# A change to a kernel

A Trainium2 kernel in Tile for eight cores. Each change is traced through the code before it is run; then its result is given, and at the end why.

## The inputs

From the reference program:

~~~python
D_MODEL = 1024
BATCH = 1
SEQ = 512
DEPTH = 2
GRID_W = 64
CTX_LEN = 256
HEAD_DIM = 64
MIX_W = D_MODEL
POOL_W = MIX_W // 4
POOL_WINDOWS = (2, 4, 8, 16)
POOL_GW = POOL_W // len(POOL_WINDOWS)
ATT_W = MIX_W // 2
ATT_HEADS = ATT_W // HEAD_DIM
ATT_KV_HEADS = max(1, ATT_HEADS // 4)
ATT_GROUP = ATT_HEADS // ATT_KV_HEADS
ATT_KV_W = ATT_KV_HEADS * HEAD_DIM
WINDOW = 128
ATT_BLOCK = 128
HG_VW = MIX_W - POOL_W - ATT_W
HG_HEADS = HG_VW // HEAD_DIM
HG_DK = HEAD_DIM
HG_DV = HEAD_DIM
HG_KW = HG_HEADS * HG_DK
HG_CHUNK = 64
IN_SIZES = (POOL_W, ATT_W, ATT_KV_W, ATT_KV_W, HG_KW, HG_KW, HG_KW, HG_VW, HG_VW)
IN_W = sum(IN_SIZES)
D_FF = 4 * D_MODEL
ROPE_BASE = 10000.0
EPS = 1e-6
NEG_BIG = -1e30
kernel_name = "hybrid_pool_swa_hgrn2_prefix_dit"
_drawn_inputs = setup_float32
def setup_float32(seed: int = 0) -> dict:
    key = jax.random.key(0)
    ks = jax.random.split(key, 20)
    nrm = lambda k, shape, s: jax.random.normal(k, shape, jnp.float32) * s
    return {
        'x': nrm(ks[0], (BATCH, SEQ, D_MODEL), 1.0),
        'c': nrm(ks[1], (BATCH, D_MODEL), 1.0),
        'ctx': nrm(ks[2], (BATCH, CTX_LEN, D_MODEL), 1.0),
        'c_ctx': nrm(ks[3], (D_MODEL,), 1.0),
        'w_ada': nrm(ks[4], (DEPTH, D_MODEL, 6 * D_MODEL), D_MODEL ** -0.5),
        'b_ada': nrm(ks[5], (DEPTH, 6 * D_MODEL), 0.02),
        'norm1_w': 1.0 + nrm(ks[6], (DEPTH, D_MODEL), 0.1),
        'w_in': nrm(ks[7], (DEPTH, D_MODEL, IN_W), D_MODEL ** -0.5),
        'pool_w': nrm(ks[8], (DEPTH, len(POOL_WINDOWS), POOL_GW, POOL_GW), POOL_GW ** -0.5),
        'pool_scale': 1.0 + nrm(ks[9], (DEPTH, POOL_W), 0.1),
        'attn_sink': nrm(ks[10], (DEPTH, ATT_HEADS), 0.5),
        'hg_lower': nrm(ks[11], (DEPTH, 2, HG_KW), 0.5),
        'hg_norm_w': 1.0 + nrm(ks[12], (DEPTH, HG_DV), 0.1),
        'w_out': nrm(ks[13], (DEPTH, MIX_W, D_MODEL), MIX_W ** -0.5),
        'norm2_w': 1.0 + nrm(ks[14], (DEPTH, D_MODEL), 0.1),
        'w_mlp1': nrm(ks[15], (DEPTH, D_MODEL, D_FF), D_MODEL ** -0.5),
        'w_mlp2': nrm(ks[16], (DEPTH, D_FF, D_MODEL), D_FF ** -0.5),
        'final_norm_w': 1.0 + nrm(ks[17], (D_MODEL,), 0.1),
    }
def setup_float32(seed=0):
    import zlib
    import numpy as np
    out = dict(_drawn_inputs(seed))
    spreads = {}
    factors = {'attn_sink': 8.0, 'hg_lower': 8.0}
    for name, (base, spread) in spreads.items():
        noise = np.random.default_rng([zlib.crc32(name.encode()), seed]).standard_normal(out[name].shape)
        drawn = base * np.exp(spread * noise) if base else spread * noise
        out[name] = __import__('jax').numpy.asarray(drawn.astype(out[name].dtype))
    for name, factor in factors.items():
        out[name] = (out[name] * factor).astype(out[name].dtype)
    return out
def setup_inputs():
    return {k: jnp.asarray(v).astype(jnp.bfloat16) for k, v in setup_float32(0).items()}
~~~

## The kernel

This version passes the check below. Parts that the changes do not touch are left out, as marked.

~~~python
from concourse import mybir, bass
import numpy as np
import ml_dtypes
AF = mybir.ActivationFunctionType
ALU = mybir.AluOpType
AX = mybir.AxisListType
BF = mybir.dt.bfloat16
F32 = mybir.dt.float32
U16 = mybir.dt.uint16
G8 = [list(range(8))]
ALL = ("core_a", "core_b", "hbm")
EPS = 1e-6
CH = 32
BIG = 1e36
def input_shard_spec():
    return {
        "x": (None, ALL, None),
        "ctx": (None, ALL, None),
        "w_ada": (None, None, ALL),
        "b_ada": (None, ALL),
        "w_mlp1": (None, None, ALL),
        "w_mlp2": (None, ALL, None),
        "attn_sink": (None, ALL),
        "hg_lower": (None, None, ("core_a", "core_b")),
        "pool_scale": (None, ALL),
    }
# ... lines 27 to 78 left out
def _mask_consts():
    s = np.arange(128)[:, None]
    t = np.arange(128)[None, :]
    same = s // CH == t // CH
    return np.stack([same & (s <= t), same & (s >= t)], 1).astype(np.uint16).reshape(128, 256)
# ... lines 84 to 99 left out
def kernel(tc, ins, outs):
# ... lines 101 to 104 left out
    class Seq:
        def __init__(self, eng, key):
            self.eng, self.key = eng, key
        def __getattr__(self, name):
            f = getattr(self.eng, name)
            def call(*a, **k):
                r = f(*a, **k)
                if track["on"]:
                    prev = track.get(self.key)
                    if prev is not None:
                        tc.add_manual_dep(r.ins, prev.ins.name, mybir.DependencyInfo(mybir.DependencyClass.NoSync, mybir.DependencyReason.SCHED_ONLY), reason="order")
                    track[self.key] = r
                return r
            return call
    act, dve, pe = Seq(nc.scalar, "act"), Seq(nc.vector, "dve"), Seq(nc.tensor, "pe")
    act.preload_act_table_set("natural_log_exp_and_others")
    with tc.sbuf_pool(name="sb", bufs=1) as sb, tc.psum_pool(name="ps", bufs=1) as ps:
        cnt = [0]
        inlayer = [None]
        def T(shape, dt=BF, name="t", tag=None, bufs=None):
            cnt[0] += 1
            if tag is None:
                if inlayer[0] is None:
                    tag = "%s_%d" % (name, cnt[0])
                else:
                    base = name if name != "t" else "%s_%s_%s" % (name, "x".join(map(str, shape)), "f" if dt == F32 else "b")
                    n = inlayer[0].get(base, 0)
                    inlayer[0][base] = n + 1
                    tag = "%s_%d" % (base, n)
            return sb.tile(shape, dt, name=tag if inlayer[0] is None else "%s_%d" % (name, cnt[0]), tag=tag, bufs=bufs)
        def P1():
            return ps.tile([128, 512], F32, name="p1", tag="p1", bufs=2)
        def PT1():
            return ps.tile([128, 512], F32, name="pt", tag="pt", bufs=1)
        def PJ():
            return ps.tile([128, 512], F32, name="pj", tag="pj", bufs=2)
        def P2():
            return ps.tile([128, 1024], F32, name="p2", tag="p2", bufs=1)
        junk = ps.tile([128, 512], F32, name="junk", tag="junk", bufs=1)
        def dep(a, b):
            tc.add_manual_dep(a.ins, b.ins.name, mybir.DependencyInfo(mybir.DependencyClass.Sync, mybir.DependencyReason.DATA), reason="paced")
        def fill(n):
            for _ in range(n):
                pe.matmul(junk[:], lhsT=ident, rhs=cb[:, 0:512], start=True, stop=True)
        def warm(n, after, src=None):
            if track["on"]:
                return
            with tc.high_priority(offset=-3000):
                for _ in range(n):
                    r = cb[:, 0:512] if src is None else src
                    m = pe.matmul(junk[:, 0:r.shape[1]], lhsT=ident, rhs=r, start=True, stop=True)
                    dep(m, after)
        gate_inst = [None]
        def ld(out, in_):
            i = nc.sync.dma_start(out=out, in_=in_)
            if gate_inst[0] is not None:
                dep(i, gate_inst[0])
        wada0 = T([128, 8, 768], name="wada", tag="wada")
        def ld_wada(w, l, j):
            ld(w[:, :, j * 256:(j + 1) * 256], ins["w_ada"][l, :, j * 256:(j + 1) * 256].rearrange("(k p) c -> p k c", p=128))
# ... lines 165 to 179 left out
        def C(n):
            return cb[:, off[n][0]:off[n][0] + off[n][1]]
# ... lines 182 to 186 left out
        VT = T([128, 44], F32)
        def load_ada1():
            w = T([128, 8, 768], name="wada", tag="wada")
            for j in range(3):
                ld_wada(w, 1, j)
            wada.append(w)
        Wqk, Wn, Wg, Wo, W1, W2 = [], [], [], [], [], []
        sinkT, plw, vecs_in = [], [], []
        def col(l, o, n):
            return ins["w_in"][l][:, bass.ds(o, n)].rearrange("(k p) c -> p k c", p=128)
        def load_qk(l):
            a = T([128, 8, 128], name="wqk", tag="wqk")
            ld(a[:, :, 0:64], col(l, pid * 64 + 256, 64))
            ld(a[:, :, 64:128], col(l, (pid // 4) * 64 + 768, 64))
            Wqk.append(a)
        def load_in(l):
            wi = ins["w_in"][l]
            if l == 1:
                load_qk(l)
            b = T([128, 8, 352], name="wn", tag="wn")
            for i, (o, n) in enumerate(((1024, 64), (1280, 64), (1536, 64))):
                ld(b[:, :, i * 64:(i + 1) * 64], col(l, (pid // 2) * 64 + o, 64))
            ld(b[:, :, 192:224], col(l, pid * 32 + 1792, 32))
            ld(b[:, :, 224:288], col(l, (pid // 4) * 64 + 896, 64))
            ld(b[:, :, 288:352], col(l, (pid // 2) * 64, 64))
            Wn.append(b)
# ... lines 213 to 230 left out
        def prep(l, after):
            sc, h = vecs_in[l]
            f = sinkT[l][0]
            dep(dve.tensor_copy(f[0:32, 2:3], sc[:]), after)
            dep(dve.tensor_copy(f[:, 3:4], h[:]), after)
        def load_out(l):
            o = T([128, 8, 1024], name="wo", tag="wo")
            wo = ins["w_out"][l]
            ld(o[0:64], wo[256:768, :].rearrange("(r p) c -> p r c", p=64))
            ld(o[64:96], wo[768:1024, :].rearrange("(r p) c -> p r c", p=32))
            ld(o[96:128], wo[0:256, :].rearrange("(r p) c -> p r c", p=32))
            Wo.append(o)
        def load_mlp(l):
            a = T([128, 8, 512], name="w1", tag="w1")
            ld(a[:], ins["w_mlp1"][l].rearrange("(k p) c -> p k c", p=128))
            b = T([128, 4, 1024], name="w2", tag="w2")
            ld(b[:], ins["w_mlp2"][l].rearrange("(k p) c -> p k c", p=128))
            W1.append(a), W2.append(b)
# ... lines 249 to 255 left out
        def load_consts():
            ld(cb[:], cb_d[:, :])
            ld(cf[:], cf_d[:, :])
            ld(mk[:].rearrange("p a b -> p (a b)"), mk_d[:, :])
            ld(bd[:].rearrange("p a b -> p (a b)"), bd_d[bass.ds(pid // 2, 1), :, :].rearrange("g p f -> (g p) f"))
            ld(hl[:].rearrange("p a b c -> p (a b c)"), ins["hg_lower"][:, :, :].rearrange("a b c -> (a b c)")[None, :].to_broadcast([128, 256]))
        load_qk(0)
        ld_wada(wada0, 0, 2)
        AT = T([128, 2, 6, 128], name="AT")
# ... lines 265 to 273 left out
        with tc.collective(replica_groups=G8, shared_outs=shared, sems=28) as cc:
            sems = list(cc.sems)
            def bcast(dst, src, **kw):
                s = sems.pop()
                inc = cc.remote_dma_broadcast_einops(dst, src, remote_sem=s, **kw)
                return lambda: cc.wait_inc(s, inc, acquire=[dst])
            def AG(dst, src):
                return bcast(dst, src, repeat="R p f -> S p R f")
            def AGT2(dst, src):
                ws = [bcast(dst[:, 4 * i:4 * i + 4].rearrange("p k (r t) -> p k r t", r=8), src[:, 4 * i:4 * i + 4], repeat="R p k t -> S p k R t") for i in range(2)]
                return lambda: [w() for w in ws]
            def AGT(dst, src):
                return bcast(dst[:].rearrange("p k (r t) -> p k r t", r=8), src[:], repeat="R p k t -> S p k R t")
            def sigm(r, z, tmp):
                act.activation(tmp, z, AF.Exp, scale=-1.0)
                act.activation(tmp, tmp, AF.Ln, bias=1.0)
                act.activation(r, tmp, AF.Exp, scale=-1.0)
# ... lines 291 to 293 left out
            def silu_c():
                vp = P1()
                pe.matmul(vp[:, 0:16], lhsT=Vc[:], rhs=ident[0:16, 0:16], start=True, stop=True)
                dve.tensor_scalar(cz[:], vp[:, 0:16], -43.0, None, ALU.max)
                sigm(ct[:], cz[:], ct[:])
                dve.tensor_tensor(sil[:].rearrange("p a b -> p (a b)"), cz[:], ct[:], ALU.mult)
            def vecs():
                vp = P1()
                pe.matmul(vp[:, 0:44], lhsT=Vn[:], rhs=ident[0:44, 0:44], start=True, stop=True)
                dve.tensor_copy(VT[:], vp[:, 0:44])
            bT = [VT[:, 0:6], VT[:, 6:12]]
            nw = [[VT[:, 12 + 8 * l:20 + 8 * l], VT[:, 28 + 8 * l:36 + 8 * l]] for l in range(2)]
            def ada_mm(l, p, js, after=None):
                for j in js:
                    for k in range(8):
                        m = pe.matmul(p[:, j * 2:(j + 1) * 2], lhsT=wada[l][:, k, j * 128:(j + 1) * 128], rhs=sil[:, :, k], start=(k == 0), stop=(k == 7))
                        if after is not None:
                            dep(m, after)
            def ada(l, p=None):
                if p is None:
                    p = P1()
                    ada_mm(l, p, range(6))
                m = T([128, 6, 2], name="mT")
                r = dve.tensor_tensor(m[:], p[:, 0:12].rearrange("p (j c) -> p j c", c=2), bT[l][:, :, None].to_broadcast([128, 6, 2]), ALU.add)
                w = AG(mallT[l][:], m[:].rearrange("p j c -> p (j c)"))
                return w, r
            def ada_post(l):
                m = mallT[l][:].rearrange("p r (j c) -> p (r j) c", c=2)
                r = {}
                for i in range(2):
                    A = T([128, 8, 2], F32)
                    B = T([128, 8, 2], F32)
                    dve.scalar_tensor_tensor(A[:], m[:, (3 * i + 1) * 8:(3 * i + 2) * 8, :], 1.0, nw[l][i][:, :, None].to_broadcast([128, 8, 2]), ALU.add, ALU.mult)
                    dve.tensor_copy(B[:], m[:, 3 * i * 8:(3 * i + 1) * 8, :])
                    r["A%d" % i], r["B%d" % i] = A, B
                return r
            def ada_gate(l, r, i, after=None):
# ... lines 331 to 336 left out
                for hf in range(2):
                    p = PJ()
                    for k in range(4):
                        m = pe.matmul(p[0:96, k * 128:(k + 1) * 128], lhsT=gm[:, hf * 4 + k, :], rhs=ident, start=True, stop=True)
# ... lines 341 to 351 left out
            def diag_rstd(a, b):
                act.activation(st[a:b, 5:6], st[a:b, 4:5], AF.Ln, bias=epst[a:b])
                act.activation(st[a:b, 6:7], st[a:b, 5:6], AF.Exp, scale=-0.5)
                act.activation(dg[a:b, a:b], ident[a:b, a:b], AF.Identity, scale=st[a:b, 6:7])
            def rstd_fin(a, b, n=3):
                dve.reduce_sum(st[a:b, 4:5], st[a:b, 0:n], axis=AX.X)
                diag_rstd(a, b)
            def modL(dst, A, B):
                px, py = PJ(), PJ()
                h = T([128, 8, 64], name="hown")
                at = {0: (px, 0), 1: (px, 1), 4: (px, 2), 5: (px, 3), 2: (py, 0), 3: (py, 1), 6: (py, 2), 7: (py, 3)}
# ... lines 363 to 377 left out
            def modT(a, b, A, B, c, after=None):
                n = b - a
                p = P1() if after is None else PT1()
                h = T([128, 8, n], name="hown")
                for k in range(8):
# ... lines 383 to 395 left out
            CHK = ((0, 512), (512, 768), (768, 1024))
            def resid(p, a, b, G, last=False, chk=CHK, after=None):
                for i, (c0, c1) in enumerate(chk):
                    cs = slice(c0, c1)
                    ty = T([96, 512], F32, name="ty", tag="ty%d" % (i % 2))
                    tv = ty[a:b, 0:c1 - c0]
                    ti = dve.tensor_tensor(tv, p[i], G[a:b, cs], ALU.mult)
                    if after is not None:
                        dep(ti, after)
                    dve.tensor_tensor(xr[a:b, cs], xr[a:b, cs], tv, ALU.add)
                    if not last:
                        pool_e.tensor_copy(xn[a:b, cs], xr[a:b, cs])
                    act.activation(tv, xr[a:b, cs], AF.Square, scale=1.0 / 32, accum_out=st[a:b, i:i + 1])
            act.activation(xn[:], xb[:], AF.Square, scale=1.0 / 32, accum_out=st[:, 4:5])
            silu_c()
            diag_rstd(0, 96)
            raw_l = modT(0, 64, None, None, 0)
            wl = AGT(hTl[0], raw_l)
            vecs()
            adp = P1()
            ada_mm(0, adp, range(6))
            dve.tensor_copy(xr[:], xb[:])
            w, gate_inst[0] = ada(0, adp)
            warm(9, gate_inst[0], wada[0][:, 0, 0:512])
            load_in(0)
            load_consts()
            load_g(0)
            gate_inst[0] = None
            w()
            mods = [ada_post(0), None]
            md = mods[0]
            wl()
            def modk(x, k, c):
                if k % 3 == 2 and c == 0:
                    return act.activation(x, x, AF.Identity, scale=md["A0"][:, k, c:c + 1], bias=md["B0"][:, k, c:c + 1])
                return dve.tensor_scalar(x, x, md["A0"][:, k, c:c + 1], md["B0"][:, k, c:c + 1], ALU.mult, ALU.add)
            for k in range(8):
                mi = modk(hTl[0][:, k, :], k, 0)
                if k == 0:
                    m0 = mi
            mcs = []
            raw_c = modT(64, 96, None, None, 1, m0)
            wc = AGT(hTc[0], raw_c)
            wc()
            for k in range(8):
                mcs.append(modk(hTc[0][:, k, :], k, 1))
            own_l = T([128, 8, 64])
            own_c = T([128, 8, 32])
            for o, rw, c in ((own_l, raw_l, 0), (own_c, raw_c, 1)):
                n = 64 if c == 0 else 32
                pool_e.tensor_tensor(o[:], rw[:], md["A0"][:, :, c:c + 1].to_broadcast([128, 8, n]), ALU.mult)
                pool_e.tensor_tensor(o[:], o[:], md["B0"][:, :, c:c + 1].to_broadcast([128, 8, n]), ALU.add)
            def qk_lat(l):
                qkl = P1()
                for k in range(8):
                    mm = pe.matmul(qkl[:], lhsT=Wqk[l][:, k, :], rhs=hTl[0][:, k, :], start=(k == 0), stop=(k == 7))
                    if k == 0:
                        gate_inst[0] = mm
                sv, inlayer[0] = inlayer[0], None
                if l == 0:
                    load_out(0)
                load_mlp(l)
                if l == 0:
                    load_ada1()
                gate_inst[0] = None
                inlayer[0] = sv
                qb = T([128, 512], name="qb")
                qbi = act.copy(qb[:], qkl[:])
                rp = P1()
                pe.matmul(rp[:], lhsT=C("rot"), rhs=qb[:], start=True, stop=True)
                t1 = T([128, 512])
                t2 = T([128, 512])
                dve.tensor_tensor(t1[:], qb[:], C("cos"), ALU.mult)
                dve.tensor_tensor(t2[:], rp[:], C("sin"), ALU.mult)
                qT = T([64, 512], name="qT")
                kT = T([64, 512], name="kT")
                dve.tensor_tensor(qT[:], t1[0:64], t2[0:64], ALU.add)
                kTi = dve.tensor_tensor(kT[:], t1[64:128], t2[64:128], ALU.add)
                return qT, kT, kTi, mm
            def lower_bound(after):
                lb = T([128, 2, 64], F32, name="lb", tag="lb")
                oml = T([128, 2, 64], F32, name="oml", tag="oml")
                dep(dve.tensor_tensor(lb[:], hl[:, 1], hl[:, 0], ALU.subtract), after)
                dve.tensor_scalar(lb[:], lb[:], -43.0, None, ALU.max)
                sigm(lb[:], lb[:], oml[:])
                dve.tensor_scalar(oml[:], lb[:], -1.0, 1.0, ALU.mult, ALU.add)
                return lb, oml
            nextl = {}
            for l in range(2):
                inlayer[0] = nextl
                nextl = {}
                ctxq = l == 0
                nt = 96 if ctxq else 64
                md = mods[l]
                def gates(l=l, md=md, nt=nt, ctxq=ctxq):
                    gp = PJ()
                    for m in range(2):
                        for k in range(8):
                            pe.matmul(gp[:, m * 96:m * 96 + 64], lhsT=Wg[l][:, k, m * 128:(m + 1) * 128], rhs=own_l[:, k, :], start=(k == 0), stop=(k == 7))
                        if ctxq:
                            for k in range(8):
                                pe.matmul(gp[:, m * 96 + 64:m * 96 + 96], lhsT=Wg[l][:, k, m * 128:(m + 1) * 128], rhs=own_c[:, k, :], start=(k == 0), stop=(k == 7))
                    gz = T([128, 2, nt], F32, name="gz")
                    gr = T([128, 2, nt], F32, name="gr")
                    gs = T([128, 8, nt], name="gs")
                    dve.tensor_scalar(gz[:], gp[:, 0:192].rearrange("p (m t) -> p m t", m=2)[:, :, 0:nt], -43.0, None, ALU.max)
                    sigm(gr[:], gz[:], gr[:])
                    dve.scalar_tensor_tensor(gz[:], gz[:], sinkT[l][0][:, 3:4], gr[:], ALU.mult, ALU.mult)
                    for r in range(8):
                        q = (r % 4) * 32
                        pool_e.tensor_copy(gs[64:96, r, :], gz[q:q + 32, r // 4, :])
                    return gs
                if l == 1:
                    gs = gs_next
                HL, HC = hTl[0], hTc[0]
                qT, kT, kTi, qmm = qk_next if l == 1 else qk_lat(0)
                zc = T([128, 6, 192], F32, name="zc", tag="x8")
                nat = T([128, 6, 160], name="nat")
                def proj_tile(ti):
                    p = PJ()[:]
                    for k in range(8):
                        if ti < 2:
                            lh = HC[:, k, ti * 128:(ti + 1) * 128]
                        else:
                            lh = HL[:, k, (ti - 2) * 128:(ti - 1) * 128]
                        pe.matmul(p[:, 0:352], lhsT=lh, rhs=Wn[l][:, k, :], start=(k == 0), stop=(k == 7))
                    dve.tensor_scalar(zc[:, ti, :], p[:, 0:192], -43.0, None, ALU.max)
                    act.copy(nat[:, ti, :], p[:, 192:352])
                sg = T([128, 6, 192], F32, name="sg", tag="x4b")
                tmp = T([128, 6, 192], F32, name="tmp", tag="x4c")
                hq = T([128, 6, 64], name="hq")
                kk = T([128, 6, 128], name="kk")
                qt = T([128, 6, 2, 64], name="qt")
                kt = T([128, 6, 2, 64], name="kt")
                vb = T([128, 6, 4, 32], name="vb")
                ZT = T([128, 6, 2, 128], name="ZT")
                Hs = T([128, 48], F32, name="Hs")
                U = T([128, 32, 24], F32, name="U", tag="x2")
                if l == 1:
                    gg = T([128, 6, 128], F32, name="gg")
                    lb, oml = lbs
                gsgn = -1.0 if l == 0 else 1.0
                rslot = {0: 0, 1: 16, 2: 8}
                last_k = [None]
                def hg_group(g, mcs=()):
                    sl = slice(2 * g, 2 * g + 2)
                    nw = 2 if l == 0 or g == 0 else 0
                    act.activation(tmp[:, sl], zc[:, sl], AF.Exp, scale=-1.0)
                    act.activation(tmp[:, sl], tmp[:, sl], AF.Ln, bias=1.0)
                    act.activation(sg[:, sl], tmp[:, sl], AF.Exp, scale=-1.0)
                    pool_e.tensor_tensor(hq[:, sl], zc[:, sl, 0:64], sg[:, sl, 0:64], ALU.mult)
                    if l == 0:
                        pool_e.tensor_scalar(kk[:, sl], sg[:, sl, 64:192], -1.0, 1.0, ALU.mult, ALU.add)
                        gsrc = tmp[:, sl, 64:192]
                    else:
                        fv = sg[:, sl, 64:192]
                        bc = lambda a: a[:].rearrange("p a b -> p (a b)")[:, None, :].to_broadcast([128, 2, 128])
                        dve.tensor_tensor(fv, fv, bc(oml), ALU.mult)
                        dve.tensor_tensor(fv, fv, bc(lb), ALU.add)
                        pool_e.tensor_scalar(kk[:, sl], fv, -1.0, 1.0, ALU.mult, ALU.add)
                        act.activation(gg[:, sl], fv, AF.Ln)
                        gsrc = gg[:, sl]
                    pool_e.tensor_tensor(vb[:, sl], nat[:, sl, None, 0:32].to_broadcast([128, 2, 4, 32]), C("vmask").rearrange("p (c v) -> p c v", c=4)[:, None, :, :].to_broadcast([128, 2, 4, 32]), ALU.mult)
                    yield
                    ep = P1()
                    epv = ep[:, 0:256].rearrange("p (d t c) -> p d t c", d=2, t=2)
                    for d in range(2):
                        pe.matmul(ep[:, d * 128:(d + 1) * 128], lhsT=cf[:, d * 128:(d + 1) * 128], rhs=gsrc[:, :, d * 64:(d + 1) * 64], start=True, stop=True)
                    for i in range(2):
                        pe.matmul(ep[:, 256 + i * 8:256 + (i + 1) * 8], lhsT=gsrc[:, i, :], rhs=cf[:, 256:264], start=True, stop=True)
                    yield
                    eq = T([128, 2, 2, 64], F32, name="eq", tag="eq", bufs=2)
                    ek = T([128, 2, 2, 64], F32, name="ek", tag="ek", bufs=2)
                    act.activation(ek[:], epv.rearrange("p d t c -> p t d c"), AF.Exp, scale=-gsgn)
                    act.activation(eq[:], epv.rearrange("p d t c -> p t d c"), AF.Exp, scale=gsgn)
                    ki = dve.scalar_tensor_tensor(kt[:, sl].rearrange("p t d c -> p (t d c)"), ek[:].rearrange("p t d c -> p (t d c)"), BIG, kk[:, sl].rearrange("p t c -> p (t c)"), ALU.min, ALU.mult)
                    warm(nw, ki)
                    last_k[0] = ki
                    dv = [ki]
                    for d in range(2):
                        dv.append(dve.scalar_tensor_tensor(qt[:, sl, d, :], eq[:, :, d, :], BIG, hq[:, sl, :], ALU.min, ALU.mult))
                    rs_ = rslot[g]
                    dv.append(dve.tensor_copy(Hs[0:64, 16 * g:16 * g + 16], ep[0:64, 256:272]))
                    dve.tensor_copy(Hs[64:128, 2 * rs_:2 * rs_ + 16], ep[64:128, 256:272][:, ::-1])
                    if mcs:
                        for d in dv:
                            dep(d, mcs[7])
                    yield
                    up = P1()
                    for i in range(2):
                        pe.matmul(up[:, i * 128:(i + 1) * 128], lhsT=kt[:, 2 * g + i].rearrange("p d c -> p (d c)"), rhs=vb[:, 2 * g + i].rearrange("p c v -> p (c v)"), start=True, stop=True)
                    inner = ctxq or g > 0
                    if inner:
                        zp = PJ()
                        for i in range(2):
                            pe.matmul(zp[:, i * 256:i * 256 + 128], lhsT=qt[:, 2 * g + i].rearrange("p d c -> p (d c)"), rhs=ident, start=True, stop=True)
                            pe.matmul(zp[:, i * 256 + 128:i * 256 + 256], lhsT=kt[:, 2 * g + i].rearrange("p d c -> p (d c)"), rhs=ident, start=True, stop=True)
                    yield
                    uv = up[:, 0:256].rearrange("p (c v) -> p v c", v=32)
                    act.copy(U[0:64, :, 8 * g:8 * g + 8], uv[0:64])
                    act.copy(U[64:128, :, rs_:rs_ + 8], uv[64:128][:, :, ::-1])
                    if inner:
                        act.copy(ZT[:, sl].rearrange("p t a b -> p (t a b)"), zp[:])
                        yield
                        aps = [PJ(), PJ()]
                        for i in range(2):
                            for d in range(2):
                                r = slice(d * 64, d * 64 + 64)
                                pe.matmul(aps[d][:, i * 128:(i + 1) * 128], lhsT=ZT[r, 2 * g + i, 1, :], rhs=ZT[r, 2 * g + i, 0, :], start=True, stop=True)
                        yield
                        for d in range(2):
                            dve.copy_predicated(AT[:, d, sl], mk[:, None, d, :].to_broadcast([128, 2, 128]), aps[d][:, 0:256].rearrange("p (t s) -> p t s", t=2))
                def qk_ctx():
                    qkc = PT1()
                    for k in range(8):
                        pe.matmul(qkc[:, 0:256], lhsT=Wqk[l][:, k, :], rhs=HC[:, k, :], start=(k == 0), stop=(k == 7))
                    kcT = T([64, 256], name="kcT")
                    dve.tensor_copy(kcT[:], qkc[64:128, 0:256])
                    qcT = None
                    if ctxq:
                        qcT = T([64, 256], name="qcT")
                        dve.tensor_scalar(qcT[:], qkc[0:64, 0:256], 0.125, None, ALU.mult)
                    return kcT, qcT
                msrc = T([128, 8, nt], name="msrc")
                hm = T([128, 8], F32)
                last_av = [None]
                sinkf, sinkb = sinkT[l]
                def att(i, qsrc, blocks, dst):
                    n = len(blocks)
                    w_ = n * 128
                    sp = P2() if n > 2 else PJ()
                    for j, (ka, m, va) in enumerate(blocks):
                        o = sp[:, j * 128:(j + 1) * 128]
                        pe.matmul(o, lhsT=qsrc, rhs=ka, start=True, stop=m is None)
                        if m is not None:
                            pe.matmul(o, lhsT=ident, rhs=m, start=False, stop=True)
                    pe.matmul(sp[:, w_:w_ + 1], lhsT=C("avg"), rhs=sinkb[:], start=True, stop=True)
                    yield
                    dve.reduce_max(hm[:, i:i + 1], sp[:, 0:w_ + 1], axis=AX.X, negate=True)
                    den = T([128, 2], F32)
                    PW = T([128, 648], name="PW", tag="PW", bufs=3)
                    PT_ = T([128, 640], name="PT", tag="PT", bufs=2)
                    act.activation(PW[:, 0:w_ + 1], sp[:, 0:w_ + 1], AF.Exp, bias=hm[:, i:i + 1], accum_out=den[:, 0:1])
                    yield
                    dve.reciprocal(den[:, 1:2], den[:, 0:1])
                    dve.tensor_scalar(PW[:, 0:w_], PW[:, 0:w_], den[:, 1:2], None, ALU.mult)
                    yield
                    tp = PT1() if n > 2 else sp
                    tb = tp[:, 0:n * 64].bitcast(BF)
                    for j in range(n):
                        pe.transpose(tb[:, j * 128:(j + 1) * 128], PW[:, j * 128:(j + 1) * 128], ident)
                    yield
                    if i % 2:
                        act.copy(PT_[:, 0:w_], tb[:, 0:w_])
                    else:
                        dve.tensor_copy(PT_[:, 0:w_], tb[:, 0:w_])
                    yield
                    for j, (ka, m, va) in enumerate(blocks):
                        vm = pe.matmul(tp[0:64, 384:512], lhsT=va, rhs=PT_[:, j * 128:(j + 1) * 128], start=(j == 0), stop=(j == n - 1))
                    last_av[0] = vm
                    yield
                    dve.tensor_copy(dst, tp[0:64, 384:512].rearrange("p (s t) -> p s t", t=dst.shape[2]))
                def att_lat(t):
                    bl = list(cblk)
                    if t > 0:
                        bl.append((kT[:, (t - 1) * 128:t * 128], C("mprev"), nat[:, 2 + t - 1, 32:96]))
                    bl.append((kT[:, t * 128:(t + 1) * 128], None, nat[:, 2 + t, 32:96]))
                    if t < 3:
                        bl.append((kT[:, (t + 1) * 128:(t + 2) * 128], C("mnext"), nat[:, 2 + t + 1, 32:96]))
                    return att(t, qT[:, t * 128:(t + 1) * 128], bl, msrc[0:64, 2 * t:2 * t + 2, 0:64])
                def att_ctx(t):
                    return att(4 + t, qcT[:, t * 128:(t + 1) * 128], cblk, msrc[0:64, 4 * t:4 * t + 4, 64:96])
                def hg_out(tiles, cs):
                    op = P1()
                    for n, ti in enumerate(tiles):
                        o = op[0:32, n * 128:(n + 1) * 128]
                        va = nat[:, ti, 0:32]
                        pe.matmul(o, lhsT=va, rhs=AT[:, 0, ti, :], start=True, stop=False)
                        pe.matmul(o, lhsT=va, rhs=AT[:, 1, ti, :], start=False, stop=False)
                        for c in range(4):
                            pe.matmul(op[0:32, n * 128 + c * 32:n * 128 + (c + 1) * 32], lhsT=ST[:, ti * 4 + c, :], rhs=ZT[:, ti, 0, c * 32:(c + 1) * 32], start=False, stop=(c == 3))
                    yield
                    act.copy(msrc[64:96, :, cs], op[0:32, 0:len(tiles) * 128].rearrange("p (s t) -> p s t", s=8))
                def pool_mix(tiles, cs):
                    dp = P1()
                    last = len(tiles) - 1
                    N = len(tiles) * 128
                    for n, ti in enumerate(tiles):
                        o = dp[0:64, n * 128:(n + 1) * 128]
                        dk = 1 if n == 0 else (2 if n == last else 0)
                        seq = [(ti, dk)]
                        if n > 0:
                            seq.append((ti - 1, 3))
                        if n < last:
                            seq.append((ti + 1, 4))
                        for i, (s, k) in enumerate(seq):
                            pe.matmul(o, lhsT=nat[:, s, 96:160], rhs=bd[:, k, :], start=(i == 0), stop=(i == len(seq) - 1))
                    dT = T([64, N])
                    act.copy(dT[:], dp[0:64, 0:N])
                    yield
                    yp = P1()
                    pe.matmul(yp[0:32, 0:N], lhsT=plw[l][:], rhs=dT[:], start=True, stop=True)
                    yield
                    dve.tensor_scalar(msrc[96:128, :, cs], yp[0:32, 0:N].rearrange("p (s t) -> p s t", s=8), sinkf[0:32, 2:3], None, ALU.mult)
                if l == 1:
                    wc = ctx_in(qmm)
                for ti in range(2, 6):
                    proj_tile(ti)
                h = [hg_group(0), hg_group(1, () if l else mcs), hg_group(2)]
                for _ in range(3):
                    next(h[1])
                next(h[2])
                if l == 1:
                    wc()
                track.update(on=True, act=None, dve=None, pe=None)
                kcT, qcT = qk_ctx()
                cblk = [(kcT[:, j * 128:(j + 1) * 128], None, nat[:, j, 32:96]) for j in range(2)]
                run = {"h%d" % i: h[i] for i in range(3)}
                run.update({"a%d" % t: att_lat(t) for t in range(4)})
                run["o"] = hg_out(range(2, 6), slice(0, 64))
                run["m"] = pool_mix(range(2, 6), slice(0, 64))
                if ctxq:
                    run.update({"c%d" % t: att_ctx(t) for t in range(2)})
                    run["u"] = hg_out(range(2), slice(64, 96))
                    run["n"] = pool_mix(range(2), slice(64, 96))
                order = (
                    "p0 a0 a0 h2 p1 h2 h0 g a0 h1 a1 a0 h1 a0 a1 h1 a0 h1 a1 h0 "
                    "a0 a2 a1 h2 a1 a2 h0 a1 h2 a2 a1 h0 a3 a2 h0 a2 a3 h2 F a2 "
                    "h0 h2 a3 a2 S a3 m a3 a3 h0 T m c0 c0 o a3 m o c0 c1 "
                    "c0 c1 c0 c1 c0 c1 c0 u n c1 n u c1 c1 n x0 x1 "
                    if l == 0 else
                    "p0 a0 a0 h2 p1 h2 h0 a0 h1 a1 a0 h1 a0 a1 h1 a0 h1 a1 h0 a0 "
                    "a2 a1 h2 a1 a2 h0 a1 h2 a2 a1 h0 a3 a2 h0 a2 a3 F a2 h2 a3 "
                    "h2 S a3 a2 m a3 a3 T m m o o a3 x0 "
                )
                for tok in order.split():
                    if tok in run:
                        next(run[tok], None)
                    elif tok[0] == "f":
                        fill(int(tok[1:]))
                    elif tok[0] == "p":
                        proj_tile(int(tok[1:]))
                    elif tok == "g":
                        track["on"] = False
                        prep(l, last_k[0])
                        gs = gates()
                        track["on"] = True
                    elif tok[0] == "x":
                        track["on"] = False
                        ada_gate(l, md, int(tok[1:]), last_av[0])
                        track["on"] = True
                    elif tok == "F":
                        Fs = T([128, 24], F32)
                        pool_e.memset(Fs[:], -1e4 * gsgn)
                        dve.tensor_tensor(Fs[:, 0:23], Hs[:, 1:47:2], Hs[:, 2:48:2], ALU.add)
                        FF = T([128, 32, 24], F32, name="FF", tag="x4")
                        act.activation(FF[:], Fs[:, None, :].to_broadcast([128, 32, 24]), AF.Exp, scale=gsgn)
                    elif tok == "S":
                        S0 = T([128, 32, 24])
                        dve.tensor_tensor_scan(S0[:].rearrange("p v c -> p (v c)"), U[:].rearrange("p v c -> p (v c)"), FF[:].rearrange("p v c -> p (v c)"), 0.0, ALU.add, ALU.mult)
                    elif tok == "T":
                        ST = T([128, 24, 32])
                        pool_e.memset(ST[:, 0:8], 0.0)
                        dve.tensor_copy(ST[0:64, 1:24].rearrange("p c v -> p v c"), S0[0:64, :, 0:23])
                        pool_e.tensor_copy(ST[64:128, 0:7].rearrange("p c v -> p v c"), S0[64:128, :, 0:7][:, :, ::-1])
                        dve.tensor_copy(ST[64:128, 8:24].rearrange("p c v -> p v c"), S0[64:128, :, 7:23][:, :, ::-1])
                for gen in run.values():
                    assert next(gen, 0) == 0
                track["on"] = False
                wm = bcast(mix[l][:], msrc[:], rearrange="R P S F -> S P R F")
                if l == 0:
                    sv, inlayer[0] = inlayer[0], None
                    load_in(1)
                    load_g(1)
                    inlayer[0] = sv
                wm()
                if l == 1:
                    fnw = T([64, 1024], name="fnw", tag="x4")
                    ld(fnw[:], ins["final_norm_w"][:][None, :].to_broadcast([64, 1024]))
                MX = mix[l]
                h8 = slice(64, 96)
                sq = T([128, 8, nt], name="sq", tag="x4c")
                warm(3, dve.tensor_tensor(sq[h8], MX[h8], MX[h8], ALU.mult))
                mp = P1()
                sqv = sq[h8].rearrange("p (h e) t -> p h e t", e=2)
                for e in range(2):
                    pe.matmul(mp[h8, 0:4 * nt], lhsT=C("ones64")[h8], rhs=sqv[:, :, e, :], start=(e == 0), stop=(e == 1))
                rs = T([128, 4, nt], F32, name="rs")
                act.activation(rs[h8], mp[h8, 0:4 * nt].rearrange("p (h t) -> p h t", h=4), AF.Ln, bias=epst[h8])
                rb = T([128, 4, nt], name="rb")
                warm(2, act.activation(rb[h8], rs[h8], AF.Exp, scale=-0.5))
                g4 = gs[h8].rearrange("p (h e) t -> p h e t", e=2)
                mg = T([128, 8, nt], name="mg")
                dve.tensor_tensor(mg[h8], MX[h8], gs[h8], ALU.mult)
                dve.tensor_tensor(MX[h8].rearrange("p (h e) t -> p h e t", e=2), mg[h8].rearrange("p (h e) t -> p h e t", e=2), rb[h8, :, None, :].to_broadcast([32, 4, 2, nt]), ALU.mult)
                yp = []
                for (c0, c1), pt_ in zip(CHK, (P1(), P1(), PT1())):
                    yp.append(pt_[0:nt, 0:c1 - c0])
                    for r in range(8):
                        last_wo = pe.matmul(yp[-1], lhsT=MX[:, r, :], rhs=Wo[l][:, r, c0:c1], start=(r == 0), stop=(r == 7))
                warm(8, last_wo)
                if l == 1:
                    ada_gate(l, md, 1, last_wo)
                resid(yp, 0, nt, md["G0"])
                rstd_fin(0, nt)
                own2, wl = modL(hTl[1], md["A1"], md["B1"])
                if ctxq:
                    own2c = modT(64, 96, md["A1"], md["B1"], 1)
                    wc = AGT(hTc[1], own2c)
                    ap1 = PT1()
                    ada_mm(1, ap1, range(6), last_wo)
                    w, _ = ada(1, ap1)
                    w()
                    mods[1] = ada_post(1)
                def mlp1(H, n, nsl):
                    N = 8 * n
                    hid = T([128, 4, nsl, 8, 16], name="hid", tag="x4b" if nsl == 4 else "hidc")
                    pts = [P1(), P1(), PJ(), PJ()] if nsl == 4 else None
                    if nsl == 4:
                        for kh in range(2):
                            for ft in range(4):
                                if kh == 1 and ft == 3:
                                    gate_mm[0] = mm
                                for k in range(4 * kh, 4 * kh + 4):
                                    mm = pe.matmul(pts[ft][:], lhsT=W1[l][:, k, ft * 128:(ft + 1) * 128], rhs=H[:, k, :], start=(k == 0), stop=(k == 7))
                                    if k == 4 and ft == 0 and l == 0:
                                        gate_inst[0] = mm
                                        load_out(1)
                                        gate_inst[0] = None
                    for ft in range(4):
                        if nsl == 4:
                            p = pts[ft][:]
                        else:
                            p = PJ()[:, 0:N]
                            for k in range(8):
                                pe.matmul(p, lhsT=W1[l][:, k, ft * 128:(ft + 1) * 128], rhs=H[:, k, :], start=(k == 0), stop=(k == 7))
                        rl = T([128, N], name="rl", tag="rl%d" % N, bufs=2)
                        act.activation(rl[:], p, AF.Relu)
                        rv = rl[:].rearrange("p (r t a) -> p t r a", r=8, a=16)
                        dve.tensor_tensor(hid[:, ft], rv, rv, ALU.mult)
                    return hid
                def mlp2(hid, nsl, dst):
                    src = T([128, nsl, 1024], name="rssrc", tag="x8" if nsl == 4 else "x4")
                    ws = []
                    for t in range(nsl):
                        pp = P2() if nsl == 2 else None
                        for hf in range(2):
                            p = (PJ() if hf else P1())[:] if nsl == 4 else pp[:, hf * 512:(hf + 1) * 512]
                            for ft in range(4):
                                pe.matmul(p, lhsT=hid[:, ft, t].rearrange("p r a -> p (r a)"), rhs=W2[l][:, ft, hf * 512:(hf + 1) * 512], start=(ft == 0), stop=(ft == 3))
                            if nsl == 4:
                                if hf == 0:
                                    act.copy(src[:, t, 0:512], p)
                                else:
                                    dve.tensor_copy(src[:, t, 512:1024], p)
                        if nsl == 2:
                            act.copy(src[:, t], pp[:])
                        ws.append(bcast(dst[:, t, :], src[:, t, :], rearrange="R (S a) c -> S (R a) c"))
                    return ws
                def rs_add(ws, dst, a, b, G, last=False, after=None):
                    n = b - a
                    chk = CHK if a == 0 else ((0, 512), (512, 1024))
                    if a == 0:
                        pts = [P1(), P1(), PT1()]
                        p = [pt_[a:b, 0:c1 - c0] for (c0, c1), pt_ in zip(CHK, pts)]
                    else:
                        p2 = P2()
                        p = [p2[a:b, c0:c1] for c0, c1 in chk]
                    for t in range(len(ws)):
                        ws[t]()
                        so = off["sel"][0] + t * 64
                        for i, (c0, c1) in enumerate(chk):
                            pe.matmul(p[i], lhsT=cb[:, so:so + n], rhs=dst[:, t, c0:c1], start=(t == 0), stop=(t == len(ws) - 1))
                    resid(p, a, b, G, last, chk, after)
                    rstd_fin(a, b, len(chk))
                wl()
                hid = mlp1(hTl[1], 64, 4)
                ws = mlp2(hid, 4, rsl[l])
                if ctxq:
                    wc()
                    hidc = mlp1(hTc[1], 32, 2)
                    rs_add(ws, rsl[l], 0, 64, md["G1"])
                    m1 = mods[1]
                    own_l, wl = modL(hTl[0], m1["A0"], m1["B0"])
                    wsc = mlp2(hidc, 2, rsc)
                    prep(1, gate_mm[0])
                    lbs = lower_bound(gate_mm[0])
                    sv, inlayer[0] = inlayer[0], nextl
                    gs_next = gates(1, m1, 64, False)
                    wl()
                    qk_next = qk_lat(1)
                    inlayer[0] = sv
                    def ctx_in(after, rs_add=rs_add, wsc=wsc, G=md["G1"], m1=m1):
                        rs_add(wsc, rsc, 64, 96, G, False, after)
                        own_c = modT(64, 96, m1["A0"], m1["B0"], 1, after)
                        return AGT(hTc[0], own_c)
                else:
                    rs_add(ws, rsl[l], 0, 64, md["G1"], True)
            inlayer[0] = None
            fo = T([128, 512], name="fo")
            for i in range(2):
                cs = slice(i * 512, (i + 1) * 512)
                hsl = slice(i * 64, (i + 1) * 64)
                dve.scalar_tensor_tensor(fo[hsl], xr[0:64, cs], st[0:64, 6:7], fnw[:, cs], ALU.mult, ALU.mult)
                wf = AG(fin[hsl], fo[hsl])
                wf()
                nc.sync.dma_start(out=outs[0][0][:, cs].rearrange("(r p) c -> p r c", p=64), in_=fin[hsl])
~~~

## The check

Each version is built for the chip and then run in the instruction-level simulator with its race detector on. The run must end, and the outputs must be finite and agree with the reference within bounds. A version can fail by a data race, a semaphore race, a deadlock, NaN or inf, wrong values, a read of memory that it has not written, or a refusal by the build. The simulator fills memory that was never written with NaN and refuses most reads of bytes that still belong to an earlier tile. Tile gives a tile its slot at its first write; tiles of one tag take their slots in the order in which the code first writes them, while other ready work may be reordered; a deadlock over slots is found when the kernel is built. The race detector takes semaphore waits and drains, with what follows from them, as order. Queue order serves between TensorE's matmuls and transposes, except in the row-tile case below; on another engine it does not order a compute instruction's write after an earlier compute instruction's read, whatever the distance. It also counts as data races, when nothing orders them, two engines on one PSUM bank and 32-partition quadrant, reads included; two matmuls from different row tiles of one tiling mode into one bank and quadrant; and two Pool instructions in which different Q7 cores both read or both write the same 16 partitions, the cores being counted from each operand's start partition. A wait on an engine's compute instruction covers its earlier compute instructions. Most reads of SBUF or PSUM bytes last written under another tensor's name are refused, padding included.

## Change 1, to the kernel above

~~~diff
--- before.py
+++ after.py
@@ -597,7 +597,7 @@
                     if inner:
                         act.copy(ZT[:, sl].rearrange("p t a b -> p (t a b)"), zp[:])
                         yield
-                        aps = [PJ(), PJ()]
+                        aps = [PJ(), P1()]
                         for i in range(2):
                             for d in range(2):
                                 r = slice(d * 64, d * 64 + 64)
@@ -645,7 +645,7 @@
                     for j in range(n):
                         pe.transpose(tb[:, j * 128:(j + 1) * 128], PW[:, j * 128:(j + 1) * 128], ident)
                     yield
-                    if i % 2:
+                    if i in (1, 2, 3, 5):
                         act.copy(PT_[:, 0:w_], tb[:, 0:w_])
                     else:
                         dve.tensor_copy(PT_[:, 0:w_], tb[:, 0:w_])
@@ -719,14 +719,15 @@
                     run["u"] = hg_out(range(2), slice(64, 96))
                     run["n"] = pool_mix(range(2), slice(64, 96))
                 order = (
-                    "p0 a0 a0 h2 p1 h2 h0 g a0 h1 a1 a0 h1 a0 a1 h1 a0 h1 a1 h0 "
-                    "a0 a2 a1 h2 a1 a2 h0 a1 h2 a2 a1 h0 a3 a2 h0 a2 a3 h2 F a2 "
-                    "h0 h2 a3 a2 S a3 m a3 a3 h0 T m c0 c0 o a3 m o c0 c1 "
-                    "c0 c1 c0 c1 c0 c1 c0 u n c1 n u c1 c1 n x0 x1 "
+                    "p0 a0 a0 h2 p1 a0 a0 h2 a0 a1 h1 a1 a0 h0 f2 h0 a0 h1 a1 a2 "
+                    "f2 h0 a1 a2 h0 h0 a1 h1 F h2 a2 a1 h1 h2 a1 a3 f2 a2 a2 a3 "
+                    "S h2 a2 g c0 a2 h2 a3 T a3 c0 a3 o f2 a3 o a3 m c0 c1 "
+                    "c0 c1 c0 c1 c0 m c1 c0 m c1 h0 c1 h0 c1 u n u n n x0 "
+                    "x1 "
                     if l == 0 else
-                    "p0 a0 a0 h2 p1 h2 h0 a0 h1 a1 a0 h1 a0 a1 h1 a0 h1 a1 h0 a0 "
-                    "a2 a1 h2 a1 a2 h0 a1 h2 a2 a1 h0 a3 a2 h0 a2 a3 F a2 h2 a3 "
-                    "h2 S a3 a2 m a3 a3 T m m o o a3 x0 "
+                    "p0 a0 a0 h2 p1 a0 a0 h2 a0 a1 h1 a1 a0 h0 f2 h0 a0 h1 a1 a2 "
+                    "f2 h0 a1 a2 h0 h0 a1 h1 F h2 a2 a1 h1 h2 a1 a3 f2 a2 a2 a3 "
+                    "S h2 a2 f2 a2 h2 a3 T a3 f2 a3 m o a3 o m a3 m x0 "
                 )
                 for tok in order.split():
                     if tok in run:
~~~

### Trace

1. The hunks in order.
 - `aps = [PJ(), P1()]`: the d=1 score tile moves from tag "pj" (2 slots) to "p1" (2 slots).
 - `if i in (1, 2, 3, 5)`: only i=2 changes. Its `PT_` copy moves from VectorE to ScalarE, reading the "pt" tile as bf16.
 - `order`: both layers are resequenced, `g` moves late in layer 0, and `f2` tokens reach `fill`, which writes `junk`.

2. Segment counts. `hg_group` has 7 segments when inner, else 5. `att` has 7, `hg_out` 2, `pool_mix` 3. Ahead of the order, h1 has run 3 segments and h2 one.
 - Layer 0 tokens: a0..a3, c0 and c1 have 7 each; h0 has 7, h1 4, h2 6; o 2, u 2, m 3, n 3. All reach their end.
 - Layer 1: h0 has 5 (group 0 is not inner), h1 4, h2 6, a0..a3 7 each, o 2, m 3.
 - `assert next(gen, 0) == 0` therefore meets exhausted generators in both layers. `f2` goes to `tok[0] == "f"`; `F` is upper case and has its own branch. No assertion fires.

3. Does a consumer token precede its producer?
 - `F` reads `Hs[:, 1:47:2]`. `Hs` is written in segment 3: h1 earlier, h2 at its second token, h0 at its third token on the second line. All come before `F`.
 - `S` reads all of `U`, written in segment 5: h1's second token, h0's fifth (before `F`), h2's fourth ("h1 h2 a1 a3"). All come before `S`. `T` follows `S`.
 - `o` reads `AT` and `ZT` for tiles 2..5: h1's last token is on the second line, and h2's sixth precedes `T`. In layer 0 `u` reads tiles 0,1: h0's sixth and seventh tokens come just before it. In layer 1 tiles 0,1 of `ZT` are not used.
 - h0 first reads `zc` and `nat` of tiles 0,1 after p0 and p1. a0 reads `nat` of tile 0 only in segment 6.
 Every read has its writer earlier in the code.

4. Do two "p2" or "pt" tiles overlap? P2 lives from segment 1 to 2, PT from 4 to 7.
 - Layer 0: a0(1,2), a1(1,2), a2(1) after a1(2), a2(2), then a3(1), a3(2). One P2 at a time.
 - PT: a0(7) precedes a1(4); a1(7) precedes a2(4); a2(7), after `c0`, precedes a3(4), after `T`.
 - Layer 1: a2(7) follows the second `f2` pair on its last line and a3(4) follows `T`; the earlier part equals layer 0.
 One slot suffices for each tag.

5. Can "p1" need three slots, given the new `aps[1]`? Layer 0 by hand.
 - First trips: h2's `ep` from its first to its second token: 1. h1's `up`, then h0's `ep` at h0(2): 2. h1(second token) copies `up` out, h0(3) reads `ep` out: 0. h0(4)-(5) `up`: 1.
 - Middle: h1's third token takes `aps[1]`: 1. The h2 token after `F` takes `up`: 2. h1's last token releases `aps[1]`, h2 then copies `up`: 0. After `S`, h2 takes `aps[1]`, released before `T`.
 - Last trips: `o` holds one to its second token. m's `dp` is copied in its first token; m's second token holds `yp` to its third. h0(6)-(7) hold one `aps[1]`. `u` and n's `dp` make 2, then `u` releases and n's `yp` follows.
 - Layer 1: o's `op` after m's `dp` is gone; then m's `yp`. At most 2.
 The tracked order on ScalarE, VectorE and TensorE agrees with this, so no cycle arises on "p1".

6. And "pj", where c0 and c1 hold a tile for all seven segments (`tp = ... else sp`)?
 - h1's `zp` ends before h0(4) takes its own, which ends at h0(5). h1's `aps[0]` plus h2's `zp` make 2; both go before h2's `aps[0]`.
 - With h2's `aps[0]` live, `g` takes `gp`: 2. `gp` is read only by the `dve.tensor_scalar` into `gz`, so it can leave. Then c0(1) makes 2 with `aps[0]`, which h2's last token frees before c1(1).
 - c0 and c1 together make 2; no other PJ is requested until c0(7). h0's sixth token comes after c0(7): c1's tile plus `aps[0]` is 2. x0 and x1 follow c1(7).
 `ada_gate` is partly left out, but its printed part takes one `PJ()` per half; layer 1 has neither g nor c. Closed.

7. Does the late `g` leave something unwritten? `prep` writes `sinkf[0:32, 2:3]`, read by m's and n's third segments, all after `g`. `gates` reads `sinkT[l][0][:, 3:4]`, written by `prep` just above it. `gs` is next read in `mg`, after the order. `last_k[0]` is now h0's `ki`, already traced. ScalarE, VectorE and PE work in `g` is untracked but has no input from later tokens. `gs_next` is made only after layer 0's `mg`.

8. Row tiles. `ZT[r, ...]` with r = 0:64 feeds `aps[0]`, r = 64:128 feeds `aps[1]`. The Trainium skill says different row tiles into one bank and quadrant collide. Here they are separate one-bank tiles of different tags, each written by one row tile only. A former P1 tenant's PE writes are followed by a ScalarE or VectorE read of the complete result (`U` copies, `Hs`, `eq`), and the slot is released only after that reader. So PE waits before the other row tile writes. The successor waits likewise on `copy_predicated`. No unordered row-tile pair.

9. `fill` on `junk`: ident has K=128, `cb[:, 0:512]` is 512 columns, 2 KiB of fp32, one bank. `junk` has its own bank: 2+1+2+2+1 = 8. `cb` is loaded by `load_consts`, and `warm` likewise only writes `junk`. Nothing reads it, and PE writes on one row tile are in order.

10. The i=2 copy. ScalarE may read PSUM at any dtype and write bf16 to SBUF. `tb` for n=5 is fp32 columns 0..319; av goes to 384..511 of the same bank. Could PE write that bank while ScalarE reads? The av matmul needs `PT_`, which this copy writes, so it waits for its completion. The transposes precede the copy by data. `PT_` has 2 slots, `PW` 3; a0's and a1's use is over in time.

11. Unnamed tags (`t_128x2_f_n` for `den`, the `dT` shapes) only pair different tiles across layers. Layer 1's first writes come after layer 0's last readers; within a layer each number is unique. `fo`, `x4`, `x4b`, `x4c` keep their order.

12. Forecast: no count exceeds its slots and no read precedes its writer. The riskiest new access is the row-64 matmul into the P1 slot of `aps[1]`; separate tags and the preceding tile's reader close it. A residual risk lies in the scheduling of the untracked `g` between tracked PJ users. A pass is expected.

Verdict before the run: it passes the check (chance of passing: 87 in 100).

### Result

The version passed the check.

## Why change 1 passed

A near version deadlocked:

~~~text
concourse.bass_interp.DeadlockException: Deadlock detected!
Tile t_203_1734 (needed by I-1735, InstMemset from kernel.py::760) is waiting for a slot of tag 't_128x24x32_b_0' of pool 'sb' (bufs=1); all of that tag's slots are held by t_97_710.
Tile gm_108_847 (needed by I-848, InstTensorCopy from kernel.py::334) is waiting for a slot of tag 'gm' of pool 'sb' (bufs=1); all of that tag's slots are held by gm_106_831.
Tile pj_779 (needed by I-780, InstMatmult from kernel.py::111) is waiting for a slot of tag 'pj' (without tag= or offset=, a tile's tag is its name) of pool 'ps' (bufs=2); all of that tag's slots are held by pj_701, pj_774.
[cut]
~~~

From that version to this one:

~~~diff
--- before.py
+++ after.py
@@ -598,6 +598,5 @@
                         act.copy(ZT[:, sl].rearrange("p t a b -> p (t a b)"), zp[:])
                         yield
-                        ap_ = PJ()
-                        aps = [ap_[:, 0:256], ap_[:, 256:512]]
+                        aps = [PJ(), P1()]
                         for i in range(2):
                             for d in range(2):
@@ -723,7 +722,7 @@
                     "p0 a0 a0 h2 p1 a0 a0 h2 a0 a1 h1 a1 a0 h0 f2 h0 a0 h1 a1 a2 "
                     "f2 h0 a1 a2 h0 h0 a1 h1 F h2 a2 a1 h1 h2 a1 a3 f2 a2 a2 a3 "
-                    "S h2 a2 g c0 a2 h2 a3 T a3 c0 a3 o f2 a3 o a3 m c0 h0 "
-                    "c1 c0 c1 c0 c1 c0 m c1 c0 m c1 h0 c1 h0 c1 u n u n n "
-                    "x0 x1 "
+                    "S h2 a2 g c0 a2 h2 a3 T a3 c0 a3 o f2 a3 o a3 m c0 c1 "
+                    "c0 c1 c0 c1 c0 m c1 c0 m c1 h0 c1 h0 c1 u n u n n x0 "
+                    "x1 "
                     if l == 0 else
                     "p0 a0 a0 h2 p1 a0 a0 h2 a0 a1 h1 a1 a0 h0 f2 h0 a0 h1 a1 a2 "
~~~

The rule comes from the code and the message: `PJ()` has `bufs=2`, and a slot frees only when its tile's last reader has run. In `att_ctx` n is 2, so `tp` is `sp`, and c0 and c1 each keep a PJ tile through all seven segments. h0's sixth segment takes another PJ tile and frees it only at `copy_predicated` in its seventh.

The near version ran h0's sixth segment between c0's third token and c1's first. Both slots were then taken when c1's first matmul asked. c0's remaining TensorE work, and h0's `copy_predicated` behind c1's `reduce_max` on VectorE, follow c1's instructions in the chain that `Seq` builds with `add_manual_dep`, so neither holder could finish. The message agrees: `pj_779` waits while `pj_701` and `pj_774` hold the tag. They are c1's, c0's and h0's tiles: tiles and instructions share one count, so h0's `ap_` at 774 and its four matmuls lead to c1's tile at 779, and counting back from `ST`, `t_97_710`, puts c0's tile at 701. The waits on `t_128x24x32_b_0` and `gm` are likely consequences.

Here c0's seventh token precedes h0's sixth: `c1 c0 m c1 h0 c1 h0 c1`. At h0's sixth only c1's tile is live, and `aps[0]` makes two. The kernel before the change ended h0 before its first `c0`. The near version's deadlock arose in the build, so nothing reached a chip. The pass is the simulator's; a chip is not run.

The trace in hindsight. Step 6 decided it: "c1's tile plus `aps[0]` is 2", with h0's sixth token after c0's seventh. Step 5's "p1" recount and step 2's segment counts hold. One detail in step 4 is false: "a2(7) follows the second `f2` pair on its last line". In layer 1, a2's seventh token follows the first `f2` on that line; the second comes after a3's fourth. The "pt" conclusion stands, since a2's seventh still precedes a3's fourth. Step 6 leaned on the partly left-out `ada_gate`, using only its printed `PJ()`. The result settles step 12's doubt about the untracked `g` for this build and run.

To carry over. When an order string of interleaved generators with fixed engine order is rearranged, list for each PSUM tag the tiles live at every new allocation. A generator that holds a slot through all its segments must end before a third taker of a two-slot tag starts, unless the other slot has been freed by then or what one of the two holders has left to run does not stand behind the taker's instructions, by data or in the fixed engine order.
